# A change to a kernel

A Trainium2 kernel in Tile. Each change is traced through the code before it is run; then its result is given, and at the end why.

## The inputs

From the reference program:

~~~python
D_MODEL = 1024
BATCH = 1
SEQ = 512
DEPTH = 2
MIX_A = D_MODEL // 2
RET_HEADS = 4
RET_HEAD_DIM = (D_MODEL - MIX_A) // RET_HEADS
RET_WIDTH = RET_HEADS * RET_HEAD_DIM
IN_COLS = 2 * MIX_A + 4 * RET_WIDTH
CONV_WIDTH = 31
RET_CHUNK = 128
ROPE_BASE = 10000.0
S5_GROUP = 16
S5_GROUPS = D_MODEL // S5_GROUP
S5_STATE = 64
D_FF = 4 * D_MODEL
N_EVEN = (DEPTH + 1) // 2
N_ODD = DEPTH // 2
EPS = 1e-6
kernel_name = "hybrid_conv_retention_s5_adaln_encoder"
_drawn_inputs = setup_inputs
def setup_inputs(seed: int = 0) -> dict:
    key = jax.random.key(seed)
    ks = jax.random.split(key, 32)
    f32 = jnp.float32
    def nrm(k, shape, scale):
        return jax.random.normal(k, shape, f32) * scale
    P, G, Cg = S5_STATE, S5_GROUPS, S5_GROUP
    return {
        "x": nrm(ks[0], (BATCH, SEQ, D_MODEL), 1.0),
        "c": nrm(ks[1], (BATCH, D_MODEL), 1.0),
        "norm_g": 1.0 + nrm(ks[2], (DEPTH, 2, D_MODEL), 0.05),
        "ada_w": nrm(ks[3], (DEPTH, D_MODEL, 6 * D_MODEL), 0.5 * D_MODEL ** -0.5),
        "ada_b": nrm(ks[4], (DEPTH, 6 * D_MODEL), 0.02),
        "w_in": nrm(ks[5], (N_EVEN, D_MODEL, IN_COLS), D_MODEL ** -0.5),
        "conv_w": nrm(ks[6], (N_EVEN, CONV_WIDTH, MIX_A), CONV_WIDTH ** -0.5),
        "conv_b": nrm(ks[7], (N_EVEN, MIX_A), 0.02),
        "cln_g": 1.0 + nrm(ks[8], (N_EVEN, MIX_A), 0.05),
        "cln_b": nrm(ks[9], (N_EVEN, MIX_A), 0.02),
        "w_out": nrm(ks[10], (N_EVEN, MIX_A + RET_WIDTH, D_MODEL), (MIX_A + RET_WIDTH) ** -0.5),
        "s5_lam_re": -0.5 + nrm(ks[11], (N_ODD, 2, G, P), 0.01),
        "s5_lam_im": math.pi * jnp.arange(P, dtype=f32) + nrm(ks[12], (N_ODD, 2, G, P), 0.01),
        "s5_log_step": jax.random.uniform(ks[13], (N_ODD, 2, G), f32,
                                          math.log(1e-3), math.log(1e-1)),
        "s5_b_re": nrm(ks[14], (N_ODD, 2, G, P, Cg), (2 * Cg) ** -0.5),
        "s5_b_im": nrm(ks[15], (N_ODD, 2, G, P, Cg), (2 * Cg) ** -0.5),
        "s5_c_re": nrm(ks[16], (N_ODD, 2, G, Cg, P), 0.5),
        "s5_c_im": nrm(ks[17], (N_ODD, 2, G, Cg, P), 0.5),
        "s5_d": nrm(ks[18], (N_ODD, D_MODEL), 1.0),
        "w_glu_a": nrm(ks[19], (N_ODD, D_MODEL, D_MODEL), D_MODEL ** -0.5),
        "w_glu_b": nrm(ks[20], (N_ODD, D_MODEL, D_MODEL), D_MODEL ** -0.5),
        "w_fc1": nrm(ks[21], (DEPTH, D_MODEL, D_FF), D_MODEL ** -0.5),
        "w_fc2": nrm(ks[22], (DEPTH, D_FF, D_MODEL), D_FF ** -0.5),
        "norm_f": 1.0 + nrm(ks[23], (D_MODEL,), 0.05),
    }
def setup_inputs(seed=0):
    import zlib
    import numpy as np
    out = dict(_drawn_inputs(seed))
    spreads = {}
    factors = {'conv_b': 8.0,
     'cln_g': 7.474,
     'cln_b': 27.933,
     's5_lam_re': 200.0,
     's5_lam_im': 27.128,
     's5_log_step': 37.392,
     's5_b_re': 37.008,
     's5_b_im': 36.624,
     's5_c_re': 35.352,
     's5_c_im': 36.2}
    for name, (base, spread) in spreads.items():
        noise = np.random.default_rng([zlib.crc32(name.encode()), seed]).standard_normal(out[name].shape)
        drawn = base * np.exp(spread * noise) if base else spread * noise
        out[name] = jnp.asarray(drawn.astype(out[name].dtype))
    for name, factor in factors.items():
        out[name] = (out[name] * factor).astype(out[name].dtype)
    return out
~~~

## The kernel

This version passes the check below. Parts that the changes do not touch are left out, as marked.

~~~python
import math
import numpy as np
import concourse.bacc as bacc
import concourse.bass as bass
import concourse.tile as tile
from concourse import mybir
from contextlib import ExitStack
from concourse.bass_utils import run_bass_kernel_spmd as _run
F32 = mybir.dt.float32
F32R = mybir.dt.float32r
I32 = mybir.dt.int32
AF = mybir.ActivationFunctionType
ALU = mybir.AluOpType
MUL, ADD, SUB = ALU.mult, ALU.add, ALU.subtract
P = 128
S = 512
D = 1024
NT = D // P
FF = 4096
HEADS = 4
TAPS = 31
G = 64
L = 8
NK = S // L
EPS = 1e-6
def _units(w):
    k, m = w.shape
    v = w.reshape(k // 1024, 8, P, m // P, P)
    return np.ascontiguousarray(v.transpose(3, 0, 2, 1, 4)).reshape(m // P, k // 1024, P, 1024)
# ... lines 30 to 48 left out
def _layout(i):
# ... lines 50 to 78 left out
    o["bt"] = np.tile(bt.transpose(1, 0, 2, 3), (1, 8, 1, 1))
# ... lines 80 to 83 left out
    return {k: np.ascontiguousarray(v) for k, v in o.items()}
def _fit(fn, lo, hi, deg):
    x = np.cos(np.pi * (np.arange(400) + 0.5) / 400) * (hi - lo) / 2 + (hi + lo) / 2
    return np.polynomial.Chebyshev.fit(x, fn(x), deg, domain=[lo, hi]).convert(
        kind=np.polynomial.Polynomial).coef
class Stream:
    def __init__(self, kern, srcs, loads=3, splits=2):
        self.kern, self.srcs, self.loads, self.splits = kern, list(srcs), loads, splits
        self.raws, self.units = [], []
    def __next__(self):
        k = self.kern
        while self.srcs and len(self.raws) + len(self.units) <= self.loads:
            self.raws.append(k.load_unit(self.srcs.pop(0)))
        while self.raws and len(self.units) <= self.splits:
            self.units.append(k.split_unit(self.raws.pop(0)))
        return self.units.pop(0)
class Kern:
    def __init__(self, tc, a):
        self.tc, self.nc, self.a = tc, tc.nc, a
        self.bg = []
        self.debt = 0.0
        self.fill = []
        self.pin = False
        self.stack = ExitStack()
    def step(self, us):
        self.debt += us
        while self.debt > 0 and self.bg:
            try:
                c = next(self.bg[0])
                self.debt -= c
                self.spent = getattr(self, 'spent', 0) + c
            except StopIteration:
                self.bg.pop(0)
        if not self.bg:
            self.debt = 0.0
    def drain(self, until=None):
        while self.bg and (until is None or until in self.bg):
            self.step(1.0)
    def psum(self):
        return self.pp.tile([P, 512], F32, name="ps", tag="ps")
    def work(self, shape=(P, 512), dt=F32):
        return self.wk.tile(list(shape), dt, name="wk", tag="wk")
    def mm(self, out, lhsT, rhs, start=True, stop=True, **kw):
        i = self.nc.tensor.matmul(out, lhsT=lhsT, rhs=rhs, start=start, stop=stop, **kw)
        if self.pin:
            self.tc.keep_in_program_order(i)
        return i
    def load(self, out, src):
        self.tc.keep_in_program_order(self.nc.sync.dma_start(out, src))
    def load_unit(self, src):
        raw = self.raw.tile([P, 1024], F32, name="raw", tag="raw")
        self.load(raw, src)
        return raw
    def split_unit(self, raw):
        nc = self.nc
        hi = self.wh.tile([P, 1024], F32R, name="wh", tag="wh")
        lo = self.wl.tile([P, 1024], F32R, name="wl", tag="wl")
        nc.scalar.copy(hi, raw)
        nc.vector.tensor_tensor(lo, raw, hi.bitcast(F32), SUB)
        return hi, lo, raw
    def unit(self, src):
        return self.split_unit(self.load_unit(src))
    def mm3(self, ps, w, k, x, first, last):
        hi, lo = w[0][:, k * P:(k + 1) * P], w[1][:, k * P:(k + 1) * P]
        self.mm(ps, hi, x[0], first, False)
        self.mm(ps, hi, x[1], False, False)
        self.mm(ps, lo, x[0], False, last)
# ... lines 151 to 166 left out
    def split(self, src, dst=None, tag=("hh", "hl")):
        nc = self.nc
        hi = self.hp.tile([P, 512], F32R, name=tag[0], tag=tag[0])
        lo = self.hp.tile([P, 512], F32R, name=tag[1], tag=tag[1])
        nc.scalar.copy(hi, src)
        nc.vector.tensor_tensor(lo, src, hi.bitcast(F32), SUB)
        return hi, lo
    def col_sums(self, ps, col, tiles):
        for b in range(4):
            for n, t in enumerate(tiles):
                self.mm(ps[:, col + b:col + b + 1], t[:, b * P:(b + 1) * P], self.one,
                        n == 0, n == len(tiles) - 1)
    def rsqrt(self, ps, n, scale):
        nc = self.nc
        v = self.sm.tile([P, 16], F32, name="rv", tag="rv")[:, :n]
        r = self.sm.tile([P, 16], F32, name="rr", tag="rr")[:, :n]
        t = self.sm.tile([P, 16], F32, name="rt", tag="rt")[:, :n]
# ... lines 184 to 191 left out
    def bcast(self, ps, v):
        for b in range(4):
            self.mm(ps[:, b * P:(b + 1) * P], v[:, b:b + 1].broadcast_to([P, P]), self.ident)
    def add_sq(self, i, t, last=False):
        nc = self.nc
        if i == 0:
            self.ssq = self.acc.tile([P, 512], F32, name="ssq", tag="ssq")
# ... lines 199 to 216 left out
        ps = self.psum()
# ... lines 218 to 226 left out
    def ada_ends(self):
        for d in self.ends:
            self.ada_end(*d)
    def norm_tiles(self, tiles, pb, gs, sh):
        nc, pin = self.nc, self.tc.keep_in_program_order
        hs = []
        def end():
            t, i, hi, lo = hs[-1]
            pin(nc.vector.scalar_tensor_tensor(lo, t, sh[:, i:i + 1], hi.bitcast(F32), ADD, SUB))
            hs[-1] = hi, lo
        for n, i in enumerate(tiles):
            t = self.work()
            pin(nc.vector.scalar_tensor_tensor(t, self.x[i], gs[:, i:i + 1], pb, MUL, MUL))
            if n:
                end()
            hi = self.hp.tile([P, 512], F32R, name="hh", tag="hh")
            lo = self.hp.tile([P, 512], F32R, name="hl", tag="hl")
            nc.scalar.activation(hi, t, AF.Identity, bias=sh[:, i:i + 1])
            hs.append((t, i, hi, lo))
        end()
        return hs
    def ada_load(self, l, n):
        return [self.load_unit(self.a["adn"][l, n, h]) for h in range(2)]
    def ada_mm(self, blk):
        l, n, raws = blk
        return l, n, *self.vecmat(self.cT, [lambda k: raws[k // 4][:, k % 4 * 256:(k % 4 + 1) * 256]])
    def vecmat(self, v, w):
        ps = self.psum()
        n = 256 // len(w)
        for c, part in enumerate(w):
            for h in range(2):
                for g in range(4):
                    k = 4 * h + g
                    self.mm(ps[32 * g:32 * g + 32, c * n:(c + 1) * n], v[:, k:k + 1].broadcast_to([P, 32]),
                            part(k), h == 0, h == 1, tile_position=(0, 32 * g))
        row = self.sm.tile([P, 256], F32, name="adr", tag="adr", bufs=3)
        self.nc.scalar.copy(row, ps[:, 0:256])
        return ps, row
    def vecmat_end(self, ps, row):
        for j in range(2):
            self.mm(ps[:, j:j + 1], row[:, j * P:(j + 1) * P], self.sel)
    def ada_end(self, l, n, ps, row):
        nc = self.nc
        self.vecmat_end(ps, row)
        q = l * 48 + 2 * n
        i = nc.vector.tensor_tensor(self.mod[:, q:q + 2], ps[:, 0:2], self.adab[:, q:q + 2], ADD)
        if self.pin:
            self.tc.keep_in_program_order(i)
        w, c = n // 4, 2 * (n % 4)
        if w in (1, 4):
            c += (2 * l + (w == 4)) * NT
            nc.vector.scalar_tensor_tensor(self.gs[:, c:c + 2], self.mod[:, q:q + 2], 1.0,
                                           self.ng[:, c:c + 2], ADD, MUL)
    def ada(self, blk):
        self.ada_end(*self.ada_mm(blk))
    def ada_bg(self, l, ns):
        for n in ns:
            blk = (l, n, self.ada_load(l, n))
            yield 0.0
            self.ada(blk)
            yield 0.2
    def ada_fill(self, l, n):
        self.fill = [(l, n + i, self.ada_load(l, n + i)) for i in range(2)]
    def modc(self, l, w):
        return self.mod[:, l * 48 + w * 8:l * 48 + w * 8 + 8]
    def gsc(self, l, w):
        return self.gs[:, (2 * l + w) * NT:(2 * l + w + 1) * NT]
    def mixer0(self):
        nc, tc, a = self.nc, self.tc, self.a
        with ExitStack() as st:
            mx = st.enter_context(tc.tile_pool(name="mx", bufs=1))
            cvw = mx.tile([P, 4 * TAPS], F32, name="cvw")
            cvp = mx.tile([P, 12], F32, name="cvp")
# ... lines 300 to 304 left out
            def ld(n):
                return [(0, n, self.ada_load(0, n)), (0, n + 4, self.ada_load(0, n + 4))]
            def units(us, k):
                for w, ps in us:
                    self.mm3(ps, w, k, hs[k], k == 0, k == 7)
            hs, us, cur = [], [], ld(0)
            with tc.tile_pool(name="first", bufs=4) as first:
                raws = []
                for s in order[:4]:
                    raw = first.tile([P, 1024], F32, name="rw", tag="rw")
                    self.load(raw, s)
                    raws.append(raw)
                self.pin = True
                pb = self.rstd()
                def tiles(n, cur):
                    for c in cur:
                        self.ada_end(*c)
                    hs.extend(self.norm_tiles((2 * n, 2 * n + 1), pb, self.gsc(0, 0), self.modc(0, 0)))
                cur = [self.ada_mm(blk) for blk in cur]
                nxt = ld(1)
                tiles(0, cur)
                us = [(self.split_unit(raw), self.psum()) for raw in raws]
                for n in range(4):
                    if n < 3:
# ... lines 329 to 331 left out
                    if n < 3:
                        tiles(n + 1, cur)
                    units(us, 2 * n + 1)
                self.pin = False
            pss = [ps for _, ps in us]
            del raws, us, nxt, cur
            self.load(cvw, a["cvw"])
            self.load(cvp, a["cvp"])
            mx2 = st.enter_context(tc.tile_pool(name="mx2", bufs=1))
            rope = mx2.tile([P, 2, S], F32, name="rope")
            acc = [None] * 4
            sig = {}
            def conv(i, ap):
                ac = mx.tile([P, S], F32, name=f"cacc{i}", tag=f"cacc{i}")
                acc[i] = ac
                nc.scalar.activation(ac, ap[:, 0:S], AF.Identity, bias=cvp[:, i:i + 1],
                                     scale=cvw[:, i * TAPS:i * TAPS + 1])
                for t in range(1, TAPS):
                    nc.vector.scalar_tensor_tensor(ac, ap[:, t:t + S], cvw[:, i * TAPS + t:i * TAPS + t + 1],
                                                   ac, MUL, ADD)
                    yield 0.66
            def av_done(m, ps):
                i = m // 2
                if m % 2 == 0:
                    sg = self.work()
                    nc.scalar.activation(sg, ps, AF.Sigmoid)
                    sig[i] = sg
                    return
                ap = mx.tile([P, S + 30], F32, name="apad", tag="apad", bufs=2)
                nc.gpsimd.memset(ap[:, 0:15], 0.0)
                nc.gpsimd.memset(ap[:, S + 15:S + 30], 0.0)
                nc.vector.tensor_tensor(ap[:, 15:S + 15], ps, sig[i], MUL)
                self.bg.append(conv(i, ap))
            self.bg2 = self.ada_bg(0, [8, 9, 10, 11, 16, 17, 18, 19, 12, 13, 14, 15, 20, 21])
            def bg2():
                next(self.bg2, None)
            for m, ps in enumerate(pss):
                av_done(m, ps)
            src = Stream(self, order[4:] + [a["w_qk"][i, 0] for i in range(8)] + [a["w_v"][u] for u in range(4)] +
# ... lines 371 to 374 left out
            def rope_done(which):
                def f(m, ps):
                    t1 = self.work()
                    t2 = self.work()
                    sw = self.work()
                    nc.scalar.copy(sw[0:64], ps[64:128])
                    nc.scalar.copy(sw[64:128], ps[0:64])
                    nc.vector.tensor_tensor(t1, ps, rope[:, 0, :], MUL)
                    nc.vector.tensor_tensor(t2, sw, rope[:, 1, :], MUL)
                    r = mx2.tile([P, S], F32, name=f"{which}{m}", tag=f"{which}{m}")
                    nc.vector.tensor_tensor(r, t1, t2, ADD)
                    qk[which, m] = r
                    bg2()
                return f
            self.gemm(src, 4, hs, rope_done("q"), pace=2.6)
            self.gemm(src, 4, hs, rope_done("k"), pace=2.6)
            vps = [self.psum() for _ in range(4)]
            for u in range(4):
                hi, lo, _ = next(src)
                for kk in range(2):
                    k = 2 * u + kk
                    for t in range(4):
                        hh, hl = hs[k][0][:, t * P:(t + 1) * P], hs[k][1][:, t * P:(t + 1) * P]
                        wh, wl = hi[:, kk * 512:(kk + 1) * 512], lo[:, kk * 512:(kk + 1) * 512]
                        self.mm(vps[t], hh, wh, k == 0, False)
                        self.mm(vps[t], hh, wl, False, False)
                        self.mm(vps[t], hl, wh, False, k == 7)
                self.step(3.8)
                bg2()
            vt = []
            for t in range(4):
                v = mx2.tile([P, S], F32, name=f"v{t}", tag=f"v{t}")
                nc.scalar.copy(v, vps[t])
                vt.append(v)
            gt = {}
            def g_done(m, ps):
                sg = self.work()
                nc.scalar.activation(sg, ps, AF.Sigmoid)
                g = mx2.tile([P, S], F32, name=f"g{m}", tag=f"g{m}")
                nc.vector.tensor_tensor(g, ps, sg, MUL)
                gt[m] = g
            def load_dec(h):
                dec = mx2.tile([P, 896], F32, name="dec", tag="dec", bufs=3)
                self.load(dec, a["k_dec"][:, h, :])
                return dec
            decs = [load_dec(0), load_dec(1)]
            pm = {}
            rsq = []
            stat = self.psum()
            def scores(h):
                pm[h] = []
                dec = decs.pop(0)
                if h < 2:
                    decs.append(load_dec(h + 2))
                for j in range(4):
                    ps = self.psum()
                    self.mm(ps, qk["k", h][:, j * P:(j + 1) * P], qk["q", h])
                    t = mx2.tile([P, S], F32, name="pm", tag="pm", bufs=6)
                    nc.vector.tensor_tensor(t, ps, dec[:, (3 - j) * P:(3 - j) * P + S], MUL)
                    pm[h].append(t)
            def values(h):
                rp = self.psum()
                for j in range(4):
                    self.mm(rp, vt[j][:, h * P:(h + 1) * P], pm[h][j], j == 0, j == 3)
                sq = self.work()
                nc.scalar.activation(sq, rp, AF.Square)
                nc.vector.tensor_tensor(gt[h], rp, gt[h], MUL)
                self.col_sums(stat, 4 * h, [sq])
            def gate_unit(m):
                self.gemm(src, 1, hs, lambda _, ps: g_done(m, ps), pace=2.0)
            as_ = []
            def ln_mean():
                pm_ = self.psum()
                for i in range(4):
                    self.mm(pm_, self.mean.broadcast_to([P, P]), acc[i], i == 0, i == 3)
                sqs = []
                for i in range(4):
                    nc.vector.tensor_tensor(acc[i], acc[i], pm_, SUB)
                    self.add_sq(i, acc[i])
            def ln_rstd():
                ps = self.psum()
                self.col_sums(ps, 0, [self.ssq])
                return self.rsqrt(ps, 4, 1.0 / 512)
            def ln_norm(r):
                pb = self.psum()
                self.bcast(pb, r)
                for i in range(4):
                    nc.vector.scalar_tensor_tensor(acc[i], acc[i], cvp[:, 4 + i:5 + i], pb, MUL, MUL)
                    sg = self.work()
                    nc.scalar.activation(sg, acc[i], AF.Sigmoid, bias=cvp[:, 8 + i:9 + i])
                    nc.vector.scalar_tensor_tensor(acc[i], acc[i], cvp[:, 8 + i:9 + i], sg, ADD, MUL)
                    as_.append(self.split(acc[i]))
            scores(0)
            for h in range(HEADS):
# ... lines 469 to 480 left out
                bg2()
            ws = [next(src) for _ in range(4)]
            pss = [self.psum() for _ in ws]
            def out_units(ks, xs):
                for k in ks:
                    for w, ps in zip(ws, pss):
                        self.mm3(ps, w, k, xs[k], k == 0, k == 7)
            out_units(range(4), as_)
            r = self.rsqrt(stat, 16, 1.0 / P)
            rs = []
            for h in range(HEADS):
                pb = self.psum()
                self.bcast(pb, r[:, 4 * h:4 * h + 4])
                nc.vector.tensor_tensor(gt[h], gt[h], pb, MUL)
                rs.append(self.split(gt[h]))
            out_units(range(4, 8), as_ + rs)
            st.close()
            self.open_fp()
            gate = self.modc(0, 2)
            def o_done(m, ps):
                xn = self.xp.tile([P, S], F32, name="x", tag="x")
# ... lines 502 to 508 left out
                if m == 4:
                    for _ in self.bg2:
                        pass
                    self.ada_fill(0, 22)
            for m, ps in enumerate(pss):
                o_done(m, ps)
            del ws
            self.gemm(src, 4, as_ + rs, lambda m, ps: o_done(m + 4, ps))
    def open_fp(self):
        self.fp = self.stack.enter_context(
            self.tc.tile_pool(name="fp", bufs=8, side="right", reuse_waits="tile"))
    def pre(self, l, i):
        nc = self.nc
        if i == 0:
            self.xg = []
        g = self.gsc(l, 1)[:, i:i + 1]
        hi = self.fp.tile([P, 512], F32R, name="fh", tag="fh")
        lo = self.fp.tile([P, 512], F32R, name="fl", tag="fl")
        nc.scalar.activation(hi, self.x[i], AF.Identity, scale=g)
        nc.vector.scalar_tensor_tensor(lo, self.x[i], g, hi.bitcast(F32), MUL, SUB)
        self.xg.append((hi, lo))
    def mlp(self, l, pace=0.0, each=lambda n: None):
        nc, a = self.nc, self.a
# ... lines 532 to 535 left out
        gate, shift = self.modc(l, 5), self.modc(l, 3)
        ws = [next(src) for _ in range(2)]
        pss = [self.psum() for _ in ws]
        def ahead(*ks):
            def f():
                for k in ks:
                    for w, ps in zip(ws, pss):
                        self.mm3(ps, w, k, self.xg[k], k == 0, k == 7)
            return f
        vm = []
        def shifts():
            vm.extend(self.vecmat(shift, [lambda k, w=w: w[2][:, k * P:(k + 1) * P] for w in ws]))
        pb = self.rstd(ahead(0, 1), ahead(2, 3), ahead(4, 5), shifts, ahead(6, 7))
        src.loads, src.splits = 3, 2
        cps, row = vm
        rb = self.work()
        nc.scalar.copy(rb, pb)
        hs = self.norm_tiles(range(8), pb, self.gsc(l, 1), shift)
        self.vecmat_end(cps, row)
        cm = self.sm.tile([P, 2], F32, name="cm", tag="cm", bufs=1)
        nc.scalar.copy(cm, cps[:, 0:2])
        self.ada_ends()
        del ws
        for q in range(4):
            fs = []
            def f_done(m, ps, c=None):
# ... lines 562 to 569 left out
                hi = self.fp.tile([P, 512], F32R, name="fh", tag="fh")
                lo = self.fp.tile([P, 512], F32R, name="fl", tag="fl")
                nc.scalar.copy(hi, f)
                nc.vector.tensor_tensor(lo, f, hi.bitcast(F32), SUB)
                fs.append((hi, lo))
                each(16 * q + m)
            if q == 0:
                for m, ps in enumerate(pss):
                    f_done(m, ps, cm[:, m:m + 1])
                    self.step(pace)
# ... lines 580 to 582 left out
            def o_done(m, ps):
                nc.vector.scalar_tensor_tensor(self.x[m], ps, gate[:, m:m + 1], self.x[m], MUL, ADD)
                if q == 3:
                    self.add_sq(m, self.x[m], m == 7)
                each(16 * q + 8 + m)
                if q == 3 and m == 5 and l == 0:
                    self.ada_fill(1, 10)
            self.gemm(src, 8, fs, o_done, pace=pace)
    def ops(self):
        V = self.nc.vector
        cost = [0.0]
        def charge(o):
            n = 1
            for d in o.shape[1:]:
                n *= d
            cost[0] += 0.07 + n / 960.0
        def take():
            c, cost[0] = cost[0], 0.0
            return c
        def tt(o, x, y, op=MUL):
            V.tensor_tensor(o, x, y, op)
            charge(o)
        def ts(o, x, s1, s2=None, op0=MUL, op1=None):
            V.tensor_scalar(o, x, s1, s2, op0, op1 if op1 is not None else (ADD if s2 is not None else ALU.bypass))
            charge(o)
        def stt(o, x, s, y, op0, op1):
            V.scalar_tensor_tensor(o, x, s, y, op0, op1)
            charge(o)
        def cp(o, x):
            V.tensor_copy(o, x)
            charge(o)
        def cmul(orr, oi, ar, ai, br, bi, t1, t2):
            tt(t1, ar, br)
            tt(t2, ai, bi)
            tt(orr, t1, t2, SUB)
            tt(t1, ar, bi)
            tt(t2, ai, br)
            tt(oi, t1, t2, ADD)
        return tt, ts, stt, cp, cmul, take
    def s5_powers(self, w1, w2, fr, fi, wo):
        nc, tc, a = self.nc, self.tc, self.a
        V = nc.vector
        tt, ts, stt, cp, cmul, take = self.ops()
        cnt = [0]
        def small():
            cnt[0] += 1
            return pa.tile([P, G], F32, name=f"s{cnt[0]}", tag=f"s{cnt[0]}")
        def wide():
            return pa.tile([P, 512], F32, name="wd", tag="wd", bufs=4)
        with tc.tile_pool(name="pa", bufs=1, reuse_waits="tile") as pa:
            t1, t2, t3, t4, t5 = (small() for _ in range(5))
            lr, li, dt, ph = small(), small(), small(), small()
            sgn = pa.tile([P, 1], F32, name="sgn")
            ki = pa.tile([P, G], I32, name="ki")
# ... lines 637 to 642 left out
            MAGIC = 12582912.0
            ecoef = _fit(np.exp, -0.36, 0.36, 7)
            def exp(o, x):
                ts(t1, x, -150.0, 150.0, ALU.max, ALU.min)
                ts(t2, t1, float(np.float32(1 / math.log(2))), MAGIC, MUL, ADD)
                ts(t2, t2, MAGIC, None, SUB)
                c1 = 0.693359375
                stt(t1, t2, -c1, t1, MUL, ADD)
# ... lines 651 to 659 left out
                ts(t4, t2, 0.5, MAGIC, MUL, ADD)
                ts(t4, t4, MAGIC, None, SUB)
                tt(t2, t2, t4, SUB)
                yield take()
                for p in (t4, t2):
# ... lines 665 to 676 left out
            def parts(v, bits):
                res = []
                for _ in range(3):
                    e = math.floor(math.log2(abs(v)))
                    q = 2.0 ** (e - bits + 1)
                    p = math.floor(v / q) * q
                    res.append(p)
                    v -= p
                return res + [v]
            for big in (4096.0, 1.0):
                ts(t2, ph, float(np.float32(1 / (two * big))), MAGIC, MUL, ADD)
                ts(t2, t2, MAGIC, None, SUB)
                for p in parts(two * big, 10):
                    stt(ph, t2, -p, ph, MUL, ADD)
# ... lines 691 to 707 left out
            pr = pa.tile([P, 9, G], F32, name="pr")
            pi = pa.tile([P, 9, G], F32, name="pi")
            q1 = w1.rearrange("p (m g) -> p m g", m=8)
            q2 = w2.rearrange("p (m g) -> p m g", m=8)
            nc.gpsimd.memset(pr[:, 0], 1.0)
            nc.gpsimd.memset(pi[:, 0], 0.0)
# ... lines 714 to 737 left out
            tt(t2, t3, li)
            tt(t1, t1, t2, SUB)
            tt(fi, t1, t5)
            yield take()
            er, ei = small(), small()
            def unit(r, i):
                tt(t1, r, r)
                tt(t2, i, i)
                tt(t1, t1, t2, ADD)
                ts(t1, t1, -0.5, 1.5, MUL, ADD)
                tt(r, r, t1)
                tt(i, i, t1)
            def square(r, i):
                tt(t1, r, r)
                tt(t2, i, i)
                stt(i, i, 2.0, r, MUL, MUL)
                tt(r, t1, t2, SUB)
            cp(er, co)
            cp(ei, si)
# ... lines 757 to 765 left out
            lo_r = pa.tile([P, G, 8], F32, name="lor")
            lo_i = pa.tile([P, G, 8], F32, name="loi")
            up_r = pa.tile([P, G, 8], F32, name="upr")
            up_i = pa.tile([P, G, 8], F32, name="upi")
            q1g = w1.rearrange("p (g m) -> p g m", m=8)
            q2g = w2.rearrange("p (g m) -> p g m", m=8)
            for rr, ii in ((lo_r, lo_i), (up_r, up_i)):
                nc.gpsimd.memset(rr[:, :, 0], 1.0)
# ... lines 774 to 793 left out
            for src in (fpr, fpi):
                t = wide().rearrange("p (g m) -> p g m", m=8)
                cp(t[0:64], src[0:64].rearrange("p m g -> p g m")[:, :, ::-1])
                cp(t[64:128], src[64:128].rearrange("p m g -> p g m"))
                win.append(t)
                yield take()
            for r in range(2):
                pst = self.psum()
                for b in range(4):
                    nc.tensor.transpose(pst[:, b * P:(b + 1) * P],
                                        win[r].rearrange("p g m -> p (g m)")[:, b * P:(b + 1) * P], self.ident)
                w = (w1, w2)[r]
                nc.scalar.copy(w, pst)
                for b in range(4):
                    nc.gpsimd.dma_start(self.d_pw[r, :, b * 16:(b + 1) * 16, :].rearrange("j g q -> g j q"),
                                      w[:, b * P:(b + 1) * P])
                yield 0.0
            B = 8
            for b in range(G // B):
# ... lines 813 to 818 left out
                li_ = lo_i[:, gsl].rearrange("p g (o l) -> p g o l", o=1).broadcast_to([P, B, 8, 8])
                cmul(v4(tb[0]), v4(tb[1]), ur, ui, lr_, li_, v4(w1), v4(w2))
                for r in range(2):
                    nc.gpsimd.dma_start(self.d_tab[b, :, r], tb[r])
                yield take()
    def s5_matrices(self, pl):
        nc, tc, a = self.nc, self.tc, self.a
        tt, ts, stt, cp, cmul, take = self.ops()
        def put(o, i):
            tc.keep_in_program_order(nc.gpsimd.dma_start(o, i))
        w1 = pl.tile([P, 512], F32, name="w1")
        w2 = pl.tile([P, 512], F32, name="w2")
        fri = pl.tile([P, 2, G], F32, name="fri")
        wori = pl.tile([P, 2, G, 8], F32, name="wori")
        fr, fi = fri[:, 0], fri[:, 1]
        wo = [wori[:, 0], wori[:, 1]]
        yield from self.s5_powers(w1, w2, fr, fi, wo)
        B = 8
        with tc.tile_pool(name="pb", bufs=1, reuse_waits="tile") as pb_:
            def tl(n, shape, bufs=2):
                return pb_.tile([P] + shape, F32, name=n, tag=n, bufs=bufs)
            def load(h):
                gh = slice(h * 4, h * 4 + 4)
                pb = tl("pb", [2, 512])
                bt = tl("bt", [2, 512])
                for r in range(2):
                    put(pb[:, r, :], self.d_pw[r:r + 1, :, gh, :].rearrange(
                        "o j g q -> j o (g q)").broadcast_to([8, 16, 512]))
                put(bt, a["bt"][h])
                return pb, bt
            def load_bc(b):
                bc = tl("bc", [4, B, 16])
                dk = pb_.tile([16, B, 16], F32, name="dk", tag="dk", bufs=2)
                put(bc.rearrange("p r g c -> p r (g c)"), a["bc"][b])
                put(dk.rearrange("p g c -> p (g c)"), a["dsk"][b])
                return bc, dk
            def windows(q):
                gq = slice(q * 16, (q + 1) * 16)
                kr = self.d_kr[4 * q:4 * q + 4].rearrange("b (g d c) q -> d c (b g) q", g=4, d=2)
                dt_ = self.d_t[:, gq].rearrange("(j c) g q -> j c g q", j=L)
                def join():
                    put(self.d_kk[:, gq, 0:112], kr[1, :, :, 0:112])
                    put(self.d_kk[:, gq, 112:240], kr[0])
                def row(j):
                    return lambda: put(dt_[j], self.d_kk[:, gq, (7 - j) * 16:(7 - j) * 16 + P])
                return [lambda: None, lambda: None, join, lambda: None] + [row(j) for j in range(L)]
            def next_late():
                if late:
                    late.pop(0)()
# ... lines 868 to 871 left out
            for b in range(G // B):
# ... lines 873 to 875 left out
                bp = [tl(f"bp{n}", [B, 32], 1) for n in range(2)]
                bw = [w[:, 0:P].rearrange("p (g c) -> p g c", g=B) for w in (w1, w2)]
                frb = fr[:, gsl].rearrange("p (g o) -> p g o", o=1).broadcast_to([P, B, 16])
                fib = fi[:, gsl].rearrange("p (g o) -> p g o", o=1).broadcast_to([P, B, 16])
                for h in range(2):
                    nc.gpsimd.memset(bp[h], 0.0)
                    tt(bw[0], frb, bc[:, 2 + h])
                    tt(bw[1], fib, bc[:, 3 - h])
                    op = (SUB, ADD)[h]
                    tt(bp[h][0:64, :, 0:16], bw[0][0:64], bw[1][0:64], op)
                    tt(bp[h][64:128, :, 16:32], bw[0][64:128], bw[1][64:128], op)
                    yield take()
                for s in range(2):
# ... lines 889 to 899 left out
                    tt(v4(w1), crb, wrb)
                    tt(v4(w2), cib, wib)
                    yield take()
                    tt(ve(e[:, :, 0]), v4(w1), v4(w2), SUB)
                    tt(v4(w1), crb, wib)
                    yield take()
                    tt(v4(w2), cib, wrb)
                    stt(e[:, :, 1], g2(w1), -1.0, g2(w2), MUL, SUB)
                    yield take()
                    put(self.d_e[:, gh], e)
# ... lines 910 to 913 left out
                    next_late()
                    wi = tl("eb", [4, 2, P])
                    tt(w1, pb[:, 0], bt[:, 0])
                    tt(w2, pb[:, 1], bt[:, 1])
                    yield take()
                    tt(wi[:, :, 0], g2(w1), g2(w2), SUB)
                    tt(w1, pb[:, 0], bt[:, 1])
                    yield take()
                    tt(w2, pb[:, 1], bt[:, 0])
                    tt(wi[:, :, 1], g2(w1), g2(w2), ADD)
                    put(self.d_wi[:, gh], wi)
                    next_late()
                    yield take()
                    ps = self.psum()
                    for n in range(4):
                        o = ps[32 * n:32 * n + 32, 0:P]
                        at = dict(tile_position=(0, 32 * n))
                        for r in range(2):
                            nc.tensor.matmul(o, lhsT=bp[r][:, s * 4 + n, :], rhs=e[:, n, r, :], start=r == 0,
                                             stop=False, **at)
                        o = ps[32 * n:32 * n + 16, 0:16]
                        for r in range(2):
                            nc.tensor.matmul(o, lhsT=bp[r][:, s * 4 + n, 16:32], rhs=e[:, n, r, 112:128], start=False,
                                             stop=False, **at)
                        nc.tensor.matmul(o, lhsT=self.ident[0:16, 0:16], rhs=dk[:, s * 4 + n, :], start=False,
                                         stop=True, **at)
                    kk = tl("kk", [P])
                    nc.scalar.copy(kk, ps[:, 0:P])
                    put(self.d_kr[b * 2 + s], kk)
                if b % 2:
# ... lines 944 to 947 left out
    def s5(self):
        nc, tc, a = self.nc, self.tc, self.a
        B = 8
        N = B * 66
        tiles = dict(bufs=1, reuse_waits="tile")
        def pin(i):
            return tc.keep_in_program_order(i)
        def tt(*args):
            pin(nc.vector.tensor_tensor(*args))
        with tc.tile_pool(name="s5", **tiles) as sp:
            mats = {}
            def load(b, *names):
                if b > 7:
                    return
                gsl = slice(b * B, (b + 1) * B)
                for n in names:
                    shape, src = {"wi": ([P, B, 2, P], self.d_wi[:, gsl]), "cs": ([P, 2, B * NK], self.d_tab[b]),
                                  "tt": ([P, B, P], self.d_t[:, gsl]), "e": ([P, B, 2, P], self.d_e[:, gsl])}[n]
                    t = sp.tile(shape, F32, name=n, tag=n, bufs=2)
                    self.load(t, src)
                    mats[n, b] = t
            load(0, "wi", "cs")
            srcs = []
            for m in range(8):
                srcs += [a["w_gb"][m, 0], a["w_ga"][m, 0]]
            U = 4
            raws = [self.load_unit(s) for s in srcs[:U]]
            load(0, "tt", "e")
            load(1, "wi")
            sr = sp.tile([P, 2, B, 66], F32, name="sr")
            nc.vector.memset(sr[:, :, :, 0:66:65], 0.0)
            dcys = []
            for n in range(2):
                d = sp.tile([P, B, 66], F32, name=f"dcy{n}")
                nc.vector.memset(d[0:64, :, 0:1], 0.0)
                nc.vector.memset(d[64:128, :, 65:66], 0.0)
                dcys.append(d)
            def decays(b):
                d = dcys[b % 2]
                m = self.m8[:, b * B:(b + 1) * B].rearrange("p (g o) -> p g o", o=1)
                pin(nc.scalar.copy(d[0:64, :, 1:66], m[0:64].broadcast_to([64, B, 65])))
                pin(nc.scalar.copy(d[64:128, :, 0:65], m[64:128].broadcast_to([64, B, 65])))
            def turn(out, src):
                n = src.shape[0]
                i = nc.tensor.transpose(out, src, self.ident[0:n, 0:n])
                if self.pin:
                    pin(i)
            hs, us, mid_u = [], [], {}
            def turn_u(i):
                ps = self.psum()
                for j in range(4):
                    turn(ps[:, j * P:(j + 1) * P], hs[i][:, j * P:(j + 1) * P])
                t = sp.tile([64, B, 4, 2, 16], F32, name="tu", tag="tu")
                for q in range(2):
                    pin(nc.scalar.copy(t[:, :, :, q], ps[64 * q:64 * q + 64].rearrange("p (j g c) -> p g j c", g=B, j=4)))
                mid_u[i] = t.rearrange("p g j q c -> p g (j q c)")
            def turn_u2(i):
                t = mid_u.pop(i)
                ps = self.psum()
                for g in range(B):
                    turn(ps[:, g * NK:(g + 1) * NK], t[:, g])
                u = self.hp.tile([P, B, NK], F32, name="hl", tag="hl")
                pin(nc.scalar.copy(u, ps.rearrange("p (g k) -> p g k", g=B)))
                us.append(u)
            p3 = lambda q: q.rearrange("p (g k) -> p g k", g=B)
            def inputs(b):
                wi = mats.pop(("wi", b))
                sps = [self.psum(), self.psum()]
                for r in range(2):
                    for g in range(B):
                        for h in (slice(0, 64), slice(64, P)):
                            self.mm(sps[r][h, g * NK:(g + 1) * NK], wi[:, g, r, h], us[b][:, g, :],
                                    tile_position=(0, h.start))
                return sps
            def scan(b, sps, mid):
                cs = mats.pop(("cs", b)).rearrange("p r (g k) -> p r g k", g=B)
                cc, ss = cs[:, 0], cs[:, 1]
                for r in range(2):
                    w1, w2 = self.work(), self.work()
                    tt(p3(w1), p3(sps[r]), cc, MUL)
                    tt(p3(w2), p3(sps[1 - r]), ss, MUL)
                    tt(sr[:, r, :, 1:65], p3(w1), p3(w2), ADD if r == 0 else SUB)
                xs = []
                dl = dcys[b % 2].rearrange("p g k -> p (g k)")
                for r in range(2):
                    xt = sp.tile([P, 2 + N], F32, name="xt", tag=f"xt{r}", bufs=1)
                    fl = sr[:, r].rearrange("p g k -> p (g k)")
                    pin(nc.vector.tensor_tensor_scan(xt[0:64, 2:N + 2], dl[0:64], fl[0:64], 0.0, MUL, ADD))
                    pin(nc.vector.tensor_tensor_scan(xt[64:128, 0:N][:, ::-1], dl[64:128][:, ::-1],
                                                     fl[64:128][:, ::-1], 0.0, MUL, ADD))
                    xs.append(xt[:, 2:N + 2].rearrange("p (g k) -> p g k", g=B)[:, :, 0:64])
                mid()
                hx = []
                for r in range(2):
                    w1, w2 = self.work(), self.work()
                    tt(p3(w1), xs[r], cc, MUL)
                    tt(p3(w2), xs[1 - r], ss, MUL)
                    o = sp.tile([P, B, NK], F32, name="hx", tag=f"hx{r}", bufs=1)
                    tt(o, p3(w1), p3(w2), SUB if r == 0 else ADD)
                    hx.append(o)
                return hx
            zs, yt = [], {}
            def outputs(b, hx):
                t, e = mats.pop(("tt", b)), mats.pop(("e", b))
                yp = self.psum()
                for n in range(4):
                    for x, w in ((us[b], t), (hx[0], e[:, :, 0]), (hx[1], e[:, :, 1])):
                        for half in range(2):
                            g = 4 * half + n
                            self.mm(yp[64 * half:64 * half + 64, n * P:(n + 1) * P], x[:, g, :], w[:, g, :],
                                    x is us[b], x is hx[1], tile_position=(0, 64 * half))
                zy = sp.tile([64, L, 2, 4, 16], F32, name="zy", tag="zy")
                for q in range(2):
                    pin(nc.scalar.activation(zy[:, :, q].rearrange("p i g c -> p g i c"),
                                             yp[64 * q:64 * q + 64].rearrange("p (g i c) -> p g i c", g=4, i=L),
                                             AF.Gelu_apprx_tanh))
                yt[b] = zy.rearrange("p i q g c -> p i (q g c)")
            def turn_z(b):
                zy = yt.pop(b)
                ps = self.psum()
                for i in range(L):
                    turn(ps[:, i * NK:(i + 1) * NK], zy[:, i])
                hi = self.hp.tile([P, 512], F32R, name="hh", tag="hh")
                pin(nc.scalar.copy(hi, ps))
                zs.append((hi, ps))
            def low(b):
                hi, ps = zs[b]
                lo = self.hp.tile([P, 512], F32R, name="hl", tag="hl")
                tt(lo, ps, hi.bitcast(F32), SUB)
                zs[b] = (hi, lo)
            gate = self.modc(1, 2)
            keep = {}
            def done(n, ps):
                m = n // 2
                if n % 2 == 0:
                    sg = self.work()
                    nc.scalar.activation(sg, ps, AF.Sigmoid)
                    keep[m] = sg
                    return
                t = self.work()
                nc.vector.tensor_tensor(t, ps, keep.pop(m), MUL)
                nc.vector.scalar_tensor_tensor(self.x[m], t, gate[:, m:m + 1], self.x[m], MUL, ADD)
                self.add_sq(m, self.x[m], m == 7)
                self.pre(1, m)
            pss = []
            def glu(b, ws, pss):
                for w, ps in zip(ws, pss):
                    self.mm3(ps, w, b, zs[b], b == 0, b == 7)
            decays(0)
            pb = self.rstd()
            ws = [self.split_unit(r) for r in raws]
            for i in range(8):
                t = self.work()
                nc.vector.scalar_tensor_tensor(t, self.x[i], self.gsc(1, 0)[:, i:i + 1], pb, MUL, MUL)
                h = self.hp.tile([P, 512], F32, name="hh", tag="hh")
                nc.scalar.activation(h, t, AF.Identity, bias=self.modc(1, 0)[:, i:i + 1])
                hs.append(h)
                if i < 2:
                    turn_u(i)
                    turn_u2(i)
                if i == 0:
                    sps = inputs(0)
                    nc.scalar.activation(self.work()[:, 0:1], us[0][:, 0, 0:1], AF.Gelu_apprx_tanh)
                if i == 1:
                    self.ada_ends()
                    adas = [(1, n, self.ada_load(1, n)) for n in (16, 17, 18)]
            load(1, "cs")
            self.pin = True
            load(2, "wi")
            load(1, "tt", "e")
            for b in range(8):
                cur = sps
                if b + 2 < 8:
                    turn_u(b + 2)
                if b >= 1:
                    turn_z(b - 1)
                if b == 0:
                    adas = [self.ada_mm(blk) for blk in adas]
                hx = scan(b, cur, lambda: b >= 1 and low(b - 1))
                if b + 1 < 8:
                    decays(b + 1)
                    sps = inputs(b + 1)
                if b == 1:
                    for m in adas:
                        self.ada_end(*m)
                    del adas
                load(b + 3, "wi")
                load(b + 2, "cs")
                if b >= 1:
                    load(b + 1, "tt", "e")
                if b + 2 < 8:
                    turn_u2(b + 2)
                if b == 4:
                    raws = [self.load_unit(s) for s in srcs[U:U + 3]]
                if b >= 1:
                    if not pss:
                        pss = [self.psum() for _ in ws]
                    glu(b - 1, ws, pss)
                outputs(b, hx)
            self.pin = False
            turn_z(7)
            low(7)
        self.pin = False
        self.open_fp()
        self.bg.append(self.ada_bg(1, [19, 12, 13, 14, 15, 20, 21]))
        with tc.tile_pool(name="wx", **tiles) as wx:
            w2, p2 = [], []
            for n, raw in enumerate(raws):
                hi = wx.tile([P, 1024], F32R, name=f"wxh{n}")
                lo = wx.tile([P, 1024], F32R, name=f"wxl{n}")
                nc.scalar.copy(hi, raw)
                nc.vector.tensor_tensor(lo, raw, hi.bitcast(F32), SUB)
                w2.append((hi, lo))
            p2 = [self.psum() for _ in w2]
            for b in range(7):
                glu(b, w2, p2)
            glu(7, ws, pss)
            glu(7, w2, p2)
            for n, ps in enumerate(pss + p2):
                done(n, ps)
            k = U + len(w2)
            src = Stream(self, srcs[k:])
            self.gemm(src, 14 - k, zs, lambda n, ps: done(n + k, ps), pace=0.25)
            self.drain()
            self.ada_fill(1, 22)
            self.gemm(src, 2, zs, lambda n, ps: done(n + 14, ps))
    def run(self, out):
        nc, tc, a = self.nc, self.tc, self.a
        PS, DR = bass.MemoryType.PSUM, bass.MemoryType.DRAM
        with tc.tile_pool(name="cst", bufs=1) as cst, \
                tc.tile_pool(name="xp", bufs=10) as self.xp, \
                tc.tile_pool(name="hp", bufs=8) as self.hp, \
                tc.tile_pool(name="raw", bufs=7) as self.raw, \
                tc.tile_pool(name="wh", bufs=4) as self.wh, \
                tc.tile_pool(name="wl", bufs=4) as self.wl, \
                tc.tile_pool(name="wk", bufs=8) as self.wk, \
                tc.tile_pool(name="acc", bufs=1) as self.acc, \
                tc.tile_pool(name="sm", bufs=2) as self.sm, \
                tc.tile_pool(name="dr", bufs=1, space=DR) as dr, \
                tc.tile_pool(name="pp", bufs=8, space=PS) as self.pp:
            def ct(name, shape):
                return cst.tile(shape, F32, name=name)
            self.one = ct("one", [P, 1])
            self.sel = ct("sel", [P, 1])
            self.mean = ct("mean", [P, 1])
            nc.gpsimd.memset(self.mean, 1.0 / 512)
            nc.gpsimd.memset(self.one, 1.0)
            nc.gpsimd.memset(self.sel, 0.0)
            for g in range(4):
                nc.gpsimd.memset(self.sel[32 * g:32 * g + 1], 1.0)
            self.cT = ct("cT", [P, NT])
            cs = ct("cs", [P, NT])
            nc.sync.dma_start(self.cT, a["cT"])
            nc.scalar.activation(cs, self.cT, AF.Sigmoid)
            nc.vector.tensor_tensor(self.cT, self.cT, cs, MUL)
            self.x = []
            for i in range(8):
                x = self.xp.tile([P, S], F32, name="x", tag="x")
                nc.sync.dma_start(x, a["x"][i])
                self.x.append(x)
            self.ident = ct("ident", [P, P])
            self.ng = ct("ng", [P, 32])
            self.nf = ct("nf", [P, NT])
# ... lines 1211 to 1218 left out
            self.d_tab = dr.tile([8, P, 2, 512], F32, name="d_tab")
            self.d_pw = dr.tile([2, 8, G, P], F32, name="d_pw")
            self.d_e = dr.tile([P, G, 2, P], F32, name="d_e")
            self.d_wi = dr.tile([P, G, 2, P], F32, name="d_wi")
            self.d_kr = dr.tile([16, P, P], F32, name="d_kr")
            self.d_t = dr.tile([P, G, P], F32, name="d_t")
            self.d_kk = dr.tile([16, G, 240], F32, name="d_kk")
            self.mixer0()
            with tc.tile_pool(name="pl", bufs=1, reuse_waits="tile") as pl:
                self.bg.append(self.s5_matrices(pl))
                ada = self.ada_bg(1, list(range(10)))
                self.mlp(0, 3.6, lambda n: n % 6 >= 4 and next(ada, None))
                for _ in ada:
                    pass
                print("left", len(self.bg), self.debt)
                s0 = self.spent
                self.drain()
# ... lines 1236 to 1245 left out
def build(body, arrays, out_shape, out_name="out"):
    nc = bacc.Bacc("TRN2", target_bir_lowering=False, num_devices=1)
    args = {n: nc.dram_tensor(n, v.shape, mybir.dt.from_np(v.dtype), kind="ExternalInput").ap()
            for n, v in arrays.items()}
    out = nc.dram_tensor(out_name, out_shape, F32, kind="ExternalOutput").ap()
    with tile.TileContext(nc, schedule_with_timeline_sim=True) as tc:
        body(tc, args, out)
    r = _run(nc, [arrays], core_ids=[0])
    return r.results[0][out_name]
def kernel(**inputs):
    arrays = _layout(inputs)
    o = build(lambda tc, a, out: Kern(tc, a).run(out), arrays, (NT, P, S))
    o = o.reshape(D, L, NK).transpose(2, 1, 0).reshape(1, S, D)
    return np.ascontiguousarray(o)
~~~

## The check

Each version is built for the chip and then run in the instruction-level simulator with its race detector on. The run must end, and the outputs must be finite and agree with the reference within bounds. A version can fail by a data race, a semaphore race, a deadlock, NaN or inf, wrong values, a read of memory that it has not written, or a refusal by the build. The simulator fills memory that was never written with NaN and refuses most reads of bytes that still belong to an earlier tile. Tile gives a tile its slot at its first write; tiles of one tag take their slots in the order in which the code first writes them, while other ready work may be reordered; a deadlock over slots is found when the kernel is built. The race detector takes semaphore waits and drains, with what follows from them, as order. Queue order serves between TensorE's matmuls and transposes, except in the row-tile case below; on another engine it does not order a compute instruction's write after an earlier compute instruction's read, whatever the distance. It also counts as data races, when nothing orders them, two engines on one PSUM bank and 32-partition quadrant, reads included; two matmuls from different row tiles of one tiling mode into one bank and quadrant; and two Pool instructions in which different Q7 cores both read or both write the same 16 partitions, the cores being counted from each operand's start partition. A wait on an engine's compute instruction covers its earlier compute instructions. Most reads of SBUF or PSUM bytes last written under another tensor's name are refused, padding included.

## Change 1, to the kernel above

~~~diff
--- before.py
+++ after.py
@@ -1110,7 +1110,6 @@
                     nc.scalar.activation(self.work()[:, 0:1], us[0][:, 0, 0:1], AF.Gelu_apprx_tanh)
                 if i == 1:
                     self.ada_ends()
-                    adas = [(1, n, self.ada_load(1, n)) for n in (16, 17, 18)]
             load(1, "cs")
             self.pin = True
             load(2, "wi")
@@ -1121,16 +1120,17 @@
                     turn_u(b + 2)
                 if b >= 1:
                     turn_z(b - 1)
-                if b == 0:
+                if b == 7:
                     adas = [self.ada_mm(blk) for blk in adas]
+                    w2 = []
+                    for r, tag in zip(raws, ("wi", "wi", "e")):
+                        t = sp.tile([P, B, 2, P], F32R, name="w2", tag=tag, bufs=2).rearrange("p g r c -> p (g r c)")
+                        w2.append((t[:, 0:1024], t[:, 1024:2048]))
+                        pin(nc.scalar.copy(w2[-1][0], r))
                 hx = scan(b, cur, lambda: b >= 1 and low(b - 1))
                 if b + 1 < 8:
                     decays(b + 1)
                     sps = inputs(b + 1)
-                if b == 1:
-                    for m in adas:
-                        self.ada_end(*m)
-                    del adas
                 load(b + 3, "wi")
                 load(b + 2, "cs")
                 if b >= 1:
@@ -1139,30 +1139,34 @@
                     turn_u2(b + 2)
                 if b == 4:
                     raws = [self.load_unit(s) for s in srcs[U:U + 3]]
+                if b == 5:
+                    adas = [(1, n, self.ada_load(1, n)) for n in (16, 17)]
                 if b >= 1:
                     if not pss:
                         pss = [self.psum() for _ in ws]
                     glu(b - 1, ws, pss)
                 outputs(b, hx)
-            self.pin = False
+            for r, w in zip(raws, w2):
+                tt(w[1], r, w[0].bitcast(F32), SUB)
+            for m in adas:
+                self.ada_end(*m)
+            p2 = [self.psum(), self.psum()]
+            for k in range(3):
+                glu(k, w2, p2)
             turn_z(7)
+            p2.append(self.psum())
+            for k in range(3):
+                glu(k, w2[2:], p2[2:])
+            for k in range(3, 6):
+                glu(k, w2, p2)
             low(7)
+            glu(6, w2, p2)
+            glu(7, ws, pss)
+            glu(7, w2, p2)
         self.pin = False
         self.open_fp()
-        self.bg.append(self.ada_bg(1, [19, 12, 13, 14, 15, 20, 21]))
-        with tc.tile_pool(name="wx", **tiles) as wx:
-            w2, p2 = [], []
-            for n, raw in enumerate(raws):
-                hi = wx.tile([P, 1024], F32R, name=f"wxh{n}")
-                lo = wx.tile([P, 1024], F32R, name=f"wxl{n}")
-                nc.scalar.copy(hi, raw)
-                nc.vector.tensor_tensor(lo, raw, hi.bitcast(F32), SUB)
-                w2.append((hi, lo))
-            p2 = [self.psum() for _ in w2]
-            for b in range(7):
-                glu(b, w2, p2)
-            glu(7, ws, pss)
-            glu(7, w2, p2)
+        self.bg.append(self.ada_bg(1, [18, 19, 12, 13, 14, 15, 20, 21]))
+        if True:
             for n, ps in enumerate(pss + p2):
                 done(n, ps)
             k = U + len(w2)
~~~

### Trace

1. The diff, hunk by hunk.
- Hunk 1: removes the three `ada_load` calls (16, 17, 18) at `i == 1`: six `raw` tiles fewer before the loop.
- Hunk 2: moves `ada_mm` from `b == 0` to `b == 7` (tag `ps`, tag `adr`); adds three F32R tiles `w2` under tags `wi`, `wi`, `e`, whose first halves ScalarE writes; removes `ada_end` at `b == 1`.
- Hunk 3: loads ada blocks 16, 17 at `b == 5` (four `raw` tiles). After the loop `pin` stays True; VectorE writes the second halves of `w2`; `ada_end` runs; `p2` (tag `ps`) and all `glu` calls move inside pool `s5`, interleaved with `turn_z(7)` and `low(7)`. Pool `wx` goes; block 18 joins `ada_bg`.

2. Tag `raw`, 7 slots. The four units `srcs[:U]` are split into `ws` before the loop; `mm3` reads only `w[0]` and `w[1]`, so their last readers are the split instructions. At `b == 4` three tiles are loaded, at `b == 5` four more: 3 + 4 = 7. Does a load wait on something later? The three are last read by `tt(w[1], r, ...)` after the loop, the four by `ada_mm` at `b == 7`. The next `raw` allocation is in `Stream` or `ada_bg`, after both. Tiles loaded by `ada_fill(1, 10)` are consumed around `rstd` and `ada_ends` before the loop. Seven fit in seven.

3. Tags `wi` and `e`, `bufs=2`. A `w2` tile is `[P, 8, 2, 128]` of 4 bytes, 8 KiB a partition, the size of both tags, so SBUF does not grow, and `wx` (24 KiB) is gone. `wi` loads: 0, 1, 2 before the loop, `load(b + 3)` up to 7 at `b == 4`. `wi6` is last read by `inputs(6)` at `b == 5`, `wi7` by `inputs(7)` at `b == 6`. Both `wi` slots are releasable at the head of `b == 7`. `e6` is read by `outputs(6)`, `e7` (loaded at `b == 6`) is live until `outputs(7)`; the third `w2` takes the slot of `e6`. No `wi` or `e` load follows, as `load` returns for `b > 7`. None of these waits points forward.

4. Who writes `w2` before it is read? Columns 0:1024 by `nc.scalar.copy(w2[-1][0], r)`, columns 1024:2048 by the `tt` after the loop; the first `glu(k, w2, p2)` comes after both. The copy is F32 to F32R on ScalarE in SBUF, 4-byte elements at aligned offsets 0 and 4096; the matmul slices step one partition row in dim 0. Every byte read is written under the name `w2`.

5. Tag `ps`, 8 slots, by hand. A slot is held from first write to last read. `pss` (4 tiles) is first written in `glu(0, ws, pss)` at `b == 1` and read only by `done` after the pool closes, so 4 slots remain for everything else.
- `b == 1` to 5: `sps` of this trip (2), `turn_u` (freed by two scalar copies), `turn_z` (freed by `low` inside `scan`), then the next `sps`, `turn_u2`, `yp`. At the head: 4 + 2 + `turn_u` + `turn_z` = 8, with `yp` of the trip before freed by its activations. It fits, as tightly as before.
- `b == 6`: no `turn_u`. `inputs(7)` writes 2 tiles, `outputs(6)` writes `yp`.
- `b == 7`, in code order: `pss` 4, `sps(7)` 2, `turn_z(6)` 1 = 7. `ada_mm(16)` takes the eighth once `yp(6)` is released, and that tile is held until `ada_end` after the loop. `ada_mm(17)` asks for a ninth.

6. Is the ninth request a deadlock? It waits for any release. `sps(7)` are last read within the first six `tt` of `scan(7)`: `tt(p3(w1), p3(sps[r]), cc, MUL)` and the `sps[1 - r]` twin. These need `inputs(7)` (issued at `b == 6`), `cs7`, `work` slots and `sr`. They need no TensorE instruction after `ada_mm(17)` and no ScalarE instruction of trip 7. On VectorE the pinned instructions before them are those of `scan(6)`; `ada_mm` puts nothing on VectorE. So VectorE proceeds, `sps[0]` and `sps[1]` are released after `r == 1`, and `ada_mm(17)` gets a slot. `low(6)` needs `hi` from `pin(nc.scalar.copy(hi, ps))` in `turn_z(6)`, which stands before the `row` copies and the pinned `w2` copies on ScalarE. The `hl` slot for `lo` is as in the unchanged loop. The ninth request only stalls TensorE, and the chain has no cycle, given that a tile takes its slot from the free ones at its first write.

7. After `scan(7)`: held are `pss` 4 and ada 2; `sps(7)` and the `turn_z(6)` tile are gone. `yp(7)` makes 7. `ada_end` rewrites `ps[:, 0:2]` after the scalar copy into `row`, and the pinned add releases each ada tile; that add follows the three `w2` subtractions, whose inputs are ready. Then `p2[0]`, `p2[1]`: 4 + 2 = 6, plus `yp(7)` until its activations. `turn_z(7)` reads `zy`, written by those activations, and takes a slot: 7. `p2[2]` is the eighth. `low(7)` stands on VectorE after the ada adds, needs only the transposes and `hi`, and releases the turn tile. All eight requests are met.

8. Accumulation flags. `mm3` gets `first = b == 0`, `last = b == 7`. `zip(w2, p2)` with two entries in `p2` covers units 0 and 1 for k = 0, 1, 2; `glu(k, w2[2:], p2[2:])` covers unit 2 for k = 0, 1, 2; k = 3, 4, 5, then 6, then 7 cover all three. Each group sees 0 to 7 once, starting with `start`. The Trainium skill, "PSUM — Partial Sum Buffer", warns that a starting matmul or a transpose clears the written-bits of its bank; `psum()` tiles are 512 fp32, one whole bank each, so `turn_z(7)` and `p2[2]` touch no open group. `zs[7]` holds `(hi, ps)` until `low(7)`; `glu(7, ...)` comes after it, and `glu(6)` uses `zs[6]`, completed inside `scan(7)`.

9. Ada blocks of layer 1. Block n fills `mod[:, 48 + 2n : 50 + 2n]`. Blocks 16, 17 fill `gs` columns 24 to 27, blocks 18, 19 columns 28 to 31. `pre(1, m)` reads column 24 + m in `done(2m + 1)`. `done(0..6)` runs m = 0, 1, 2: columns 24 to 26, written by `ada_end` of step 7. m = 3 is `done(7)`, column 27, block 17. m = 4 is `done(9)`, the third unit of the `gemm` with `pace=0.25`, and needs block 18, now first in `ada_bg`. One `step(0.25)` runs: load 18 (cost 0), `ada` 18 (0.2, debt 0.05), load 19, `ada` 19 (debt -0.15). So a single step before `done(9)` traces both blocks. `gemm` is left out; with a step per unit there are two units ahead of `done(9)`. In the passing order block 19 came first and was due at `done(13)`; the margin shrinks but stays positive. The gate `modc(1, 2)` is blocks 8 to 11, untouched.

10. Neighbours and removed waits. `adr` has 3 slots and holds 2. The removed `wx` pool carried only its own tiles. `open_fp` now follows a pool whose last readers are the `glu(7)` matmuls; with `reuse_waits="tile"` the `pre` writes depend on `done`, which itself reads `pss` after `glu(7, ws, pss)`, and Tile orders reused bytes after the release of the tile that held them. PSUM accesses by two engines within one tile (`row` copy, then `vecmat_end`, then the add) are data dependent in sequence.

11. Weighing. No printed line forces a fault. The riskiest new access is the first write of `ada_mm(17)` with eight `ps` slots held; it is closed by `tt(p3(w2), p3(sps[1 - r]), ss, MUL)` in `scan(7)`, which releases `sps` without any later TensorE work. The residual risks are a slot deadlock if the scheduler orders differently, and block 18 arriving late in the unseen `gemm`. The forecast is a pass.

Verdict before the run: it passes the check (chance of passing: 73 in 100).

### Result

The version passed the check.

## Why change 1 passed

A near version deadlocked:

~~~text
DeadlockException: Deadlock detected!
Tile ps_7426 (needed by I-7427, InstMatmult from kernel.py::992) is waiting for a slot of tag 'ps' (without tag= or offset=, a tile's tag is its name) of pool 'pp' (bufs=8); all of that tag's slots are held by ps_6541, ps_6542, ps_6543, ps_6544, ps_7305, ps_7316, ps_7406, ps_7407.
If the tiles on a line above must be live at the same time, raise bufs= for their tag or give some of them another tag.
  line 1261, in kernel: o = build(lambda tc, a, out: Kern(tc, a).run(out), arrays, (NT, P, S))
  line 1255, in build: with tile.TileContext(nc, schedule_with_timeline_sim=True) as tc:
~~~

From that version to this one:

~~~diff
--- before.py
+++ after.py
@@ -1149,4 +1149,6 @@
             for r, w in zip(raws, w2):
                 tt(w[1], r, w[0].bitcast(F32), SUB)
+            for m in adas:
+                self.ada_end(*m)
             p2 = [self.psum(), self.psum()]
             for k in range(3):
@@ -1154,11 +1156,9 @@
             turn_z(7)
             p2.append(self.psum())
+            for k in range(3):
+                glu(k, w2[2:], p2[2:])
             for k in range(3, 6):
                 glu(k, w2, p2)
             low(7)
-            for m in adas:
-                self.ada_end(*m)
-            for k in range(3):
-                glu(k, w2[2:], p2[2:])
             glu(6, w2, p2)
             glu(7, ws, pss)
~~~

The tight place is tag `ps` with `bufs=8`. After the loop `pss` holds 4 slots until `done`, and the two `ada_mm` tiles of `b == 7` hold 2 until `ada_end`.

This version runs `for m in adas: self.ada_end(*m)` before `p2 = [self.psum(), self.psum()]`. The pinned add releases both ada tiles, so the peak is 4 + 2 (`p2`) + 1 (`turn_z(7)`) + 1 (`p2[2]`) = 8.

The near version has `ada_end` after `low(7)`. At `turn_z(7)` it holds 4 + 2 + 2 = 8, and the transpose asks for a ninth. The message lists eight holders, whose numbering matches `pss` (ps_6541 to ps_6544), the ada tiles (ps_7305, ps_7316) and `p2` (ps_7406, ps_7407). The waiting instruction comes from line 992, the `nc.tensor.transpose` in `turn`, and the only `turn` after `p2` is in `turn_z(7)`, so ps_7426 is its tile. `ada_end` is pinned behind that transpose, while `pss` and `p2` need `glu(7, ...)`, which needs `low(7)`. No holder can be released, the build stops, and no program results.

The rule comes from the message and the code: tiles of one tag live together cannot exceed `bufs`, and a waiting write needs a holder whose release does not depend on it. The moved `glu(k, w2[2:], p2[2:])` puts the starting k = 0 matmul of `p2[2]` ahead of k = 3; its effect alone is not run.

On a chip. No chip run of this version is shown, and a pass in the simulator leaves that open.

The trace in hindsight. The forecast was right. Step 7 decided it: `ada_end` releases both ada tiles before `p2`, giving 4 + 2 + 1 + 1 = 8. Step 5 overcounts the head of `b == 1`: `pss` is first written later in that trip, so its count of 8 holds only for `b == 2` to 5. This does not touch the verdict. Step 11 ranked the ninth request of `ada_mm(17)` as riskiest; the near version failed instead at the spot step 7 counted. Step 9 rested on the left-out `gemm` calling `step` per unit; step 2 rested on the left-out `rstd` consuming the `ada_fill(1, 10)` tiles. The pass settles, for this build and the simulator, both open doubts of step 11: the slot wait of step 6 and the arrival of block 18.

To carry over. When matmul groups are moved earlier while other PSUM tiles of the same tag are still held, count the live slots at each first write in pinned order, and check that a request beyond `bufs` waits on a release that does not depend on the waiting write.
